# A change to a kernel

A Trainium2 kernel in Tile for eight cores. Each change is traced through the code before it is run; then its result is given, and at the end why.

## The inputs

From the reference program:

~~~python
D_MODEL = 4096
BATCH = 1
SEQ = 256
DEPTH = 1
MIX_W = D_MODEL
HEAD_DIM = 128
ATTN_W = MIX_W // 2
CONV_W = MIX_W - ATTN_W
N_ATTN_HEADS = ATTN_W // HEAD_DIM
N_CONV_GROUPS = CONV_W // HEAD_DIM
BLOCK = 256
TOPK = 3
QCHUNK = 32
CONV_WIDTH = 3
NUM_BUCKETS = 32
MAX_DISTANCE = 128
EPS = 1e-6
PROJ_W = 4 * ATTN_W + 4 * CONV_W
kernel_name = "hymba_moba_shortconv_t5bias"
_drawn_inputs = setup_float32
def setup_float32(seed: int = 0) -> dict:
    key = jax.random.key(0)
    ks = jax.random.split(key, 8)
    x = jax.random.normal(ks[0], (BATCH, SEQ, D_MODEL), jnp.float32)
    norm_gain = 1.0 + 0.02 * jax.random.normal(ks[1], (DEPTH, D_MODEL), jnp.float32)
    w_in = jax.random.normal(ks[2], (DEPTH, D_MODEL, PROJ_W), jnp.float32) * D_MODEL ** -0.5
    conv_w = jax.random.normal(ks[3], (DEPTH, CONV_WIDTH, CONV_W), jnp.float32) * CONV_WIDTH ** -0.5
    w_out = jax.random.normal(ks[4], (DEPTH, ATTN_W + CONV_W, D_MODEL), jnp.float32) * (ATTN_W + CONV_W) ** -0.5
    rel_bias = 0.5 * jax.random.normal(ks[5], (NUM_BUCKETS, N_ATTN_HEADS), jnp.float32)
    final_gain = 1.0 + 0.02 * jax.random.normal(ks[6], (D_MODEL,), jnp.float32)
    return {"x": x, "norm_gain": norm_gain, "w_in": w_in, "conv_w": conv_w,
            "w_out": w_out, "rel_bias": rel_bias, "final_gain": final_gain}
def setup_float32(seed=0):
    import zlib
    import numpy as np
    out = dict(_drawn_inputs(seed))
    spreads = {}
    factors = {'norm_gain': 3.477, 'final_gain': 7.926, 'rel_bias': 5.913}
    for name, (base, spread) in spreads.items():
        noise = np.random.default_rng([zlib.crc32(name.encode()), seed]).standard_normal(out[name].shape)
        drawn = base * np.exp(spread * noise) if base else spread * noise
        out[name] = jnp.asarray(drawn.astype(out[name].dtype))
    for name, factor in factors.items():
        out[name] = (out[name] * factor).astype(out[name].dtype)
    return out
def setup_inputs():
    return {k: jnp.asarray(v).astype(jnp.bfloat16) for k, v in setup_float32(0).items()}
~~~

## The kernel

This version passes the check below.

~~~python
import math
import numpy as np
import concourse.bass as bass
from concourse import mybir
from concourse.masks import make_identity
AX = ("core_a", "core_b", "hbm")
F32 = mybir.dt.float32
U16 = mybir.dt.uint16
BF = mybir.dt.bfloat16
ALU = mybir.AluOpType
ACT = mybir.ActivationFunctionType
EPS = 1e-6
D = 4096
NEG = -1e30
def input_shard_spec():
    return {
        "w_out": (None, None, AX),
        "conv_w": (None, None, AX),
        "rel_bias": (None, AX),
        "final_gain": (AX,),
    }
def _bucket(n):
    n = np.maximum(n, 0)
    nf = np.maximum(n, 1).astype(np.float32)
    large = 16 + (np.log(nf / np.float32(16)) / np.float32(math.log(8.0)) * np.float32(16)).astype(np.int32)
    return np.where(n < 16, n, np.minimum(large, 31))
def _onehot():
    t = np.zeros((33, 384), np.float32)
    for i in range(384):
        d = 255 - i
        if d >= 0:
            t[int(_bucket(np.array([d]))[0]), i] = 1.0
        else:
            t[32, i] = 1.0
    return t
def kernel(tc, ins, outs):
    nc = tc.nc
    import ml_dtypes
    x = ins["x"][0, :, :]
    w_in = ins["w_in"][0, :, :].rearrange("(j p e) (s c) -> p j e s c", p=128, e=2, s=8)
    w_out = ins["w_out"][0, :, :].rearrange("(kt p) c -> p kt c", p=128)
    out = outs[0]
    onehot_d = nc.inline_tensor(_onehot().astype(ml_dtypes.bfloat16), name="onehot_tab")
    with (
        tc.sbuf_pool(name="const", bufs=1) as cst,
        tc.sbuf_pool(name="xp", bufs=1) as xp,
        tc.sbuf_pool(name="wp", bufs=16) as wp,
        tc.sbuf_pool(name="wk", bufs=1) as wk,
        tc.psum_pool(name="ps", bufs=1) as ps,
        tc.tile_pool(name="dr", bufs=1, space=bass.MemoryType.DRAM) as dr,
    ):
        def bank(tag, shape=None, dtype=F32):
            return ps.tile(shape or [128, 512], dtype, name=f"ps_{tag}", tag=tag)
        ev_a = wk.tile([128, 8, 512], BF, name="ev_a")
        ev_c = [wk.tile([128, 8, 256], BF, name=f"ev_c{i}") for i in range(2)]
        CUT = ((0, 256), (256, 512))
        ev_t = [[wk.tile([128, 8, CUT[i][1] - CUT[i][0]], U16, name=f"ev_t{t}{i}") for i in range(2)] for t in range(2)]
        ev_x = [wk.tile([128, 8, 258], U16, name=f"ev_x{g}") for g in range(2)]
        ev_s = [wk.tile([128, 8, 4 + 2 * t], U16, name=f"ev_s{t}") for t in range(2)]
        lands = [ev_x[0], ev_x[1], ev_a, ev_c[0], ev_c[1]] + ev_t[0] + ev_t[1] + ev_s
        ET = mybir.EngineType
        with (
            tc.collective(replica_groups=[list(range(8))], shared_outs=[e[:] for e in lands], sems=11) as cc,
            tc.manual_schedule(engines={ET.PE, ET.Activation, ET.DVE, ET.SP, ET.Pool}),
        ):
            sem_x = cc.sems[:2]
            sem_a, sem_c0, sem_c1 = cc.sems[2:5]
            sem_t = cc.sems[5:9]
            sem_s = cc.sems[9:]
            def gather(dst, src, sem):
                inc = cc.remote_dma_broadcast_einops(dst[:], src[:], remote_sem=sem, repeat="R p f -> S p R f")
                cc.wait_inc(sem, inc, acquire=[dst[:]])
            NL = 8
            x_sb = [xp.tile([128, 2, 256], BF, name=f"x{j}") for j in range(NL)]
            def load_x(eng, j):
                eng.dma_start(out=x_sb[j][:], in_=x[:, j * 256:(j + 1) * 256].rearrange("(t p) c -> p t c", p=128))
            load_x(nc.scalar, 0)
            ng_r = cst.tile([16, 256], BF, name="ng_r")
            nc.scalar.dma_start(out=ng_r[:], in_=ins["norm_gain"][0, :].rearrange("(a b) -> a b", b=256))
            load_x(nc.scalar, 1)
            pid = nc.sync.partition_id()
            x_own = xp.tile([128, 2, 256], BF, name="x_own")
            ng_o = cst.tile([2, 256], BF, name="ng_o")
            w1 = []
            for j in range(16):
                wt = wp.tile([128, 2, 4, 256], BF, name="w", tag="w")
                for a in range(2):
                    if j == 0 and a == 0:
                        for hf in (slice(0, 2), slice(2, 4)):
                            nc.sync.dma_start(out=wt[:, a, hf], in_=w_in[:, j, a, hf, bass.ds(pid * 256, 256)])
                        continue
                    nc.sync.dma_start(out=wt[:, a], in_=w_in[:, j, a, 0:4, bass.ds(pid * 256, 256)])
                    if a == 0 and 0 < j < NL - 1:
                        load_x(nc.sync, j + 1)
                    if j == 2 and a == 0:
                        nc.sync.dma_start(out=x_own[:], in_=x.rearrange("p (g c) -> p g c", g=4)[bass.ds((pid % 2) * 128, 128), 2:4, bass.ds((pid // 2) * 256, 256)])
                        nc.sync.dma_start(out=ng_o[:], in_=ins["norm_gain"][0, :].rearrange("(g c) -> g c", g=4)[2:4, bass.ds((pid // 2) * 256, 256)])
                w1.append(wt)
            zeros = cst.tile([128, 512], BF, name="zeros")
            nc.vector.memset(zeros[:], 0.0)
            ones_b = cst.tile([128, 128], BF, name="ones_b")
            nc.vector.memset(ones_b[:], 1.0)
            epst = cst.tile([128, 1], F32, name="epst")
            nc.vector.memset(epst[:], EPS)
            ident = cst.tile([128, 128], BF, name="ident")
            make_identity(nc, ident[:])
            identf = cst.tile([128, 128], F32, name="identf")
            make_identity(nc, identf[:])
            warm = cst.tile([128, 1], F32, name="warm")
            nc.scalar.activation(warm[:], epst[:], ACT.Sqrt)
            tab = cst.tile([33, 2], BF, name="tab")
            nc.vector.memset(tab[32:33, :], NEG)
            nc.gpsimd.dma_start(out=tab[0:32, :], in_=ins["rel_bias"][:, :])
            oh = cst.tile([33, 384], BF, name="oh")
            nc.gpsimd.dma_start(out=oh[:], in_=onehot_d[:, :])
            cw_r = cst.tile([6, 128], BF, name="cw_r")
            nc.gpsimd.dma_start(out=cw_r[:], in_=ins["conv_w"][0, :, :].rearrange("j (i c) -> (j i) c", c=128))
            wm = bank("b0")
            def spin(n, cols):
                for _ in range(n):
                    nc.tensor.matmul(wm[:, 0:cols], zeros[:, 0:128], zeros[:, 0:cols], start=True, stop=True)
            spin(5, 512)
            pg = bank("b1", [128, 16], F32)
            nc.tensor.transpose(pg[:], ng_r[:].bitcast(F32), identf[0:16, 0:16])
            gT = cst.tile([128, 32], F32, name="gT")
            nc.vector.tensor_copy(gT[:], pg[:].bitcast(BF))
            q_ps = bank("a0")
            k_ps = bank("a1")
            v_ps = bank("a2")
            z_ps = bank("a3")
            ssq = cst.tile([128, NL, 2], F32, name="ssq")
            snd_x = [wk.tile([128, 258], U16, name=f"snd_x{g}") for g in range(2)]
            gO = cst.tile([128, 4], F32, name="gO")
            xT = []
            def flip(src, tag, dst, gain, accs, first):
                tp = bank(tag, [128, 2, 128], F32)
                for t in range(2):
                    nc.tensor.transpose(tp[:, t, :], src[:, t, :].bitcast(F32), identf[:])
                tv = tp[:].bitcast(BF).rearrange("p t (c e) -> p e (t c)", e=2)
                if first:
                    for e in range(2):
                        nc.vector.tensor_scalar(out=dst[:, e, :], in0=tv[:, e, :], scalar1=gain[:, e:e + 1], scalar2=None, op0=ALU.mult)
                else:
                    nc.vector.tensor_tensor(out=dst, in0=tv, in1=gain.unsqueeze(2).to_broadcast([128, 2, 256]), op=ALU.mult)
                for t in range(2):
                    sq = wk.tile([128, 256], BF, name="sqj", tag="sqj", bufs=2)
                    nc.scalar.activation(sq[:], src[:, t, :], ACT.Square, accum_out=accs[t])
            def transp(j):
                xt = xp.tile([128, 2, 256], BF, name=f"xT{j}")
                flip(x_sb[j], "b2" if j % 2 == 0 else "b3", xt[:], gT[:, 2 * j:2 * j + 2], [ssq[:, j, t:t + 1] for t in range(2)], j == 0)
                xT.append(xt)
            def share_own(g):
                if g == 0:
                    po = bank("b1", [128, 2], F32)
                    nc.tensor.transpose(po[:], ng_o[:].bitcast(F32), identf[0:2, 0:2])
                    nc.vector.tensor_copy(gO[:], po[:].bitcast(BF))
                tp = bank("b0", [128, 128], F32)
                nc.tensor.transpose(tp[:], x_own[:, g, :].bitcast(F32), identf[:])
                nc.vector.tensor_tensor(
                    out=snd_x[g][:, 0:256].bitcast(BF).rearrange("p (e c) -> p e c", e=2), in0=tp[:].bitcast(BF).rearrange("p (c e) -> p e c", e=2),
                    in1=gO[:, 2 * g:2 * g + 2].unsqueeze(2).to_broadcast([128, 2, 128]), op=ALU.mult)
                sq = wk.tile([128, 256], BF, name="sqj", tag="sqj", bufs=2)
                nc.scalar.activation(sq[:], x_own[:, g, :], ACT.Square, accum_out=snd_x[g][:, 256:258].bitcast(F32))
                gather(ev_x[g], snd_x[g], sem_x[g])
            def mov(j, e):
                if j < NL:
                    return xT[j][:, e, :].rearrange("p (t c) -> p t c", t=2)
                g, q = (j - NL) // 4, (j - NL) % 4
                return ev_x[g][:, 2 * q:2 * q + 2, e * 128:(e + 1) * 128].bitcast(BF)
            def mm1(j, a):
                    wt = w1[j]
                    kt = 2 * j + a
                    st, sp = kt == 0, kt == 31
                    xa = mov(j, a)
                    for s, p in ((0, q_ps), (1, k_ps), (3, z_ps)):
                        for i in range(2):
                            nc.tensor.matmul(p[:, i * 256:(i + 1) * 256].rearrange("p (t c) -> p t c", t=2), wt[:, a, s, i * 128:(i + 1) * 128], xa, start=st and i == 0, stop=sp and i == 1, skip_group_check=True)
                    for t in range(2):
                        nc.tensor.matmul(v_ps[:, t * 256:(t + 1) * 256], xa[:, t, :], wt[:, a, 2, :], start=st and t == 0, stop=sp and t == 1, skip_group_check=True)
            def conv_taps():
                pc = bank("b1", [128, 6], BF)
                nc.tensor.transpose(pc[:], cw_r[:], ident[0:6, 0:6])
                nc.vector.tensor_copy(cw[:], pc[:])
            def bias_row():
                rp = bank("b0", [2, 384])
                nc.tensor.matmul(rp[:], tab[:], oh[:], start=True, stop=True)
                nc.vector.tensor_copy(rs[:], rp[:])
                nc.gpsimd.dma_start(out=rowd[:, :], in_=rs[:])
                for h in range(2):
                    nc.gpsimd.dma_start(out=skew[h, :].rearrange("(p c) -> p c", c=384), in_=rowd[h:h + 1, :].broadcast_to([128, 384]))
            def load_bias():
                for h in range(2):
                    band = skew[h, 127:127 + 128 * 383].rearrange("(p c) -> p c", c=383)
                    nc.gpsimd.dma_start(out=bias[:, h, 0:128], in_=band[:, 128:256])
                    nc.gpsimd.dma_start(out=bias[:, h, 128:384], in_=band[:, 0:256])
            cw = cst.tile([128, 6], F32, name="cw")
            rs = cst.tile([2, 384], BF, name="rs")
            rowd = dr.tile([2, 384], BF, name="rowd")
            skew = dr.tile([2, 128 * 384], BF, name="skew")
            bias = cst.tile([128, 2, 384], BF, name="bias")
            rstd = cst.tile([128, 2], F32, name="rstd")
            rhi = cst.tile([128, 2], BF, name="rhi")
            rhf = cst.tile([128, 2], F32, name="rhf")
            rlo = cst.tile([128, 2], F32, name="rlo")
            dg = cst.tile([128, 2, 2, 128], BF, name="dg")
            rb = cst.tile([128, 256], F32, name="rb")
            rbh = cst.tile([128, 256], F32, name="rbh")
            rbq = cst.tile([128, 256], F32, name="rbq")
            transp(0)
            spin(3, 128)
            transp(1)
            for j in range(16):
                mm1(j, 0)
                if 0 < j < NL - 1:
                    transp(j + 1)
                if j in (3, 5):
                    share_own((j - 3) // 2)
                if j == 4:
                    conv_taps()
                if j == 2:
                    bias_row()
                if j == 6:
                    load_bias()
                if j == 13:
                    tot = cst.tile([128, 2], F32, name="tot")
                    tot2 = cst.tile([128, 2, 2], F32, name="tot2")
                    nc.vector.tensor_reduce(out=tot[:], in_=ssq[:].rearrange("p j t -> p t j"), axis=mybir.AxisListType.X, op=ALU.add)
                    for g in range(2):
                        nc.vector.tensor_reduce(out=tot2[:, g, :], in_=ev_x[g][:, :, 256:258].bitcast(F32).rearrange("p (q t) o -> p t (q o)", t=2), axis=mybir.AxisListType.X, op=ALU.add)
                        nc.vector.tensor_tensor(out=tot[:], in0=tot[:], in1=tot2[:, g, :], op=ALU.add)
                    nc.scalar.activation(rstd[:], tot[:], ACT.Sqrt, scale=1.0 / D, bias=epst[:])
                    nc.scalar.activation(warm[:], rstd[:, 0:1], ACT.Exp)
                    nc.vector.reciprocal(rstd[:], rstd[:])
                    nc.vector.tensor_copy(rhi[:], rstd[:])
                    nc.vector.tensor_copy(rhf[:], rhi[:])
                    nc.vector.tensor_tensor(out=rlo[:], in0=rstd[:], in1=rhf[:], op=ALU.subtract)
                    for h, half in enumerate((rhf, rlo)):
                        for t in range(2):
                            nc.vector.tensor_scalar(out=dg[:, h, t, :], in0=ident[:], scalar1=half[:, t:t + 1], scalar2=None, op0=ALU.mult)
                if j == 15:
                    rbp = bank("b0", [128, 256])
                    for h in range(2):
                        nc.tensor.matmul(rbp[:], ones_b[:], dg[:, h].rearrange("p t c -> p (t c)"), start=h == 0, stop=h == 1)
                    nc.vector.tensor_copy(rb[:], rbp[:])
                    nc.scalar.mul(rbq[:], rbp[:], 128 ** -0.5)
                    nc.scalar.mul(rbh[:], rbp[:], 0.5)
                mm1(j, 1)
            w2 = {}
            for s in (7, 6, 4, 5):
                for c in range(4):
                    wt = wp.tile([128, 8, 256], BF, name="w", tag="w")
                    j0 = 8 * (c // 2)
                    nc.sync.dma_start(out=wt[:], in_=w_in[:, j0:j0 + 8, c % 2, s, bass.ds(pid * 256, 256)])
                    w2[s, c] = wt
            fg = cst.tile([128, 512], BF, name="fg")
            nc.sync.dma_start(out=fg[:], in_=ins["final_gain"][:].rearrange("(o c) -> o c", o=1).broadcast_to([128, 512]))
            xres = xp.tile([128, 2, 512], BF, name="xres")
            nc.sync.dma_start(out=xres[:], in_=x.rearrange("(t p) c -> p t c", p=128)[:, :, bass.ds(pid * 512, 512)])
            wo = []
            for c in range(8):
                wt = xp.tile([128, 4, 512], BF, name=f"wo{c}")
                wo.append(wt)
            def load_wo(c):
                if c < 4:
                    src = w_out[:, 4 * c:4 * c + 4, :]
                else:
                    i, half = (c - 4) // 2, (c - 4) % 2
                    src = w_out[:, 16 + 8 * half:24 + 8 * half, :].rearrange("p (r i) c -> p i r c", i=2)[:, i]
                nc.sync.dma_start(out=wo[c][:], in_=src)
            for c in range(6):
                load_wo(c)
            def bc(tile):
                return tile[:].unsqueeze(1).to_broadcast([128, 2, 256])
            def v3(p):
                return p[:].rearrange("p (i c) -> p i c", i=2)
            def proj(p, s, i, alone=False):
                for kt in range(32):
                    c, jj = kt // 8, kt % 8
                    nc.tensor.matmul(
                        p[:, i * 256:(i + 1) * 256].rearrange("p (t c) -> p t c", t=2), w2[s, c][:, jj, i * 128:(i + 1) * 128], mov(8 * (c // 2) + jj, c % 2),
                        start=kt == 0 and (alone or i == 0), stop=kt == 31 and (alone or i == 1), skip_group_check=True)
            qT = wk.tile([128, 2, 256], BF, name="qT")
            kT = wk.tile([128, 2, 256], BF, name="kT")
            vS = wk.tile([128, 2, 256], BF, name="vS")
            zh = wk.tile([128, 2, 256], F32, name="zh")
            th = wk.tile([128, 2, 256], F32, name="th", tag="th")
            sz = wk.tile([128, 2, 256], F32, name="sz", tag="sz")
            nc.vector.tensor_tensor(out=qT[:], in0=v3(q_ps), in1=bc(rbq), op=ALU.mult)
            nc.vector.tensor_tensor(out=kT[:], in0=v3(k_ps), in1=bc(rb), op=ALU.mult)
            for t in range(2):
                nc.scalar.mul(vS[:, t, :], v_ps[:, t * 256:(t + 1) * 256], rstd[:, t:t + 1])
            nc.vector.tensor_tensor(out=zh[:], in0=v3(z_ps), in1=bc(rbh), op=ALU.mult)
            zc_ps = bank("b1")
            proj(zc_ps, 7, 0)
            mix_a = wk.tile([128, 512], BF, name="mix_a")
            p_sb = [wk.tile([128, 384], BF, name=f"p{h}") for h in range(2)]
            pT = [wk.tile([128, 384], BF, name=f"pT{h}") for h in range(2)]
            for h in range(2):
                s_ps = bank("a0" if h == 0 else "a1", [128, 384])
                nc.tensor.matmul(s_ps[:, 0:128], qT[:, h, 0:128], kT[:, h, 0:128], start=True, stop=False, skip_group_check=True)
                nc.tensor.matmul(s_ps[:, 128:384], qT[:, h, 128:256], kT[:, h, :], start=False, stop=True, skip_group_check=True)
                lg = wk.tile([128, 384], F32, name=f"lg{h}", tag=("zct", "g1")[h])
                nc.vector.tensor_tensor(out=lg[:], in0=s_ps[:], in1=bias[:, h, :], op=ALU.add)
                for t in range(2):
                    sl = slice(0, 128) if t == 0 else slice(128, 384)
                    nm = wk.tile([128, 1], F32, name=f"nm{h}{t}")
                    sm = wk.tile([128, 1], F32, name=f"sm{h}{t}")
                    nc.vector.reduce_max(nm[:], lg[:, sl], axis=mybir.AxisListType.X, negate=True)
                    nc.scalar.activation(p_sb[h][:, sl], lg[:, sl], ACT.Exp, bias=nm[:], accum_out=sm[:])
                    nc.vector.reciprocal(sm[:], sm[:])
                    nc.vector.tensor_scalar(out=p_sb[h][:, sl], in0=p_sb[h][:, sl], scalar1=sm[:], scalar2=None, op0=ALU.mult)
            proj(zc_ps, 7, 1)
            zch = wk.tile([128, 2, 256], F32, name="zch", tag="zch")
            zct = wk.tile([128, 2, 256], F32, name="zct", tag="zct")
            g1 = wk.tile([128, 2, 256], F32, name="g1", tag="g1")
            nc.scalar.activation(th[:], zh[:], ACT.Tanh)
            nc.vector.scalar_tensor_tensor(out=sz[:], in0=th[:], scalar=1.0, in1=zh[:], op0=ALU.add, op1=ALU.mult)
            c_ps = bank("b2")
            proj(c_ps, 6, 0)
            pt_ps = bank("a2", [128, 2, 384], BF)
            for h in range(2):
                for i in range(3):
                    nc.tensor.transpose(pt_ps[:, h, i * 128:i * 128 + 128], p_sb[h][:, i * 128:(i + 1) * 128], ident[:])
            for h in range(2):
                nc.vector.tensor_copy(pT[h][:], pt_ps[:, h, :])
            nc.vector.tensor_tensor(out=zch[:], in0=v3(zc_ps), in1=bc(rbh), op=ALU.mult)
            nc.scalar.activation(zct[:], zch[:], ACT.Tanh)
            nc.scalar.activation(warm[:], rstd[:, 0:1], ACT.Sqrt)
            nc.vector.scalar_tensor_tensor(out=g1[:], in0=zct[:], scalar=1.0, in1=zch[:], op0=ALU.add, op1=ALU.mult)
            nc.vector.tensor_tensor(out=g1[:], in0=g1[:], in1=bc(rb), op=ALU.mult)
            proj(c_ps, 6, 1)
            o_ps = bank("a3", [128, 2, 256])
            for h in range(2):
                nc.tensor.matmul(o_ps[:, h, :], vS[:, 0, h * 128:(h + 1) * 128], pT[h][:, 0:256], start=h == 0, stop=False, skip_group_check=True)
                nc.tensor.matmul(o_ps[:, h, 128:256], vS[:, 1, h * 128:(h + 1) * 128], pT[h][:, 256:384], start=False, stop=h == 1, skip_group_check=True)
            nc.vector.tensor_tensor(out=mix_a[:].rearrange("p (h c) -> p h c", h=2), in0=o_ps[:], in1=sz[:], op=ALU.mult)
            gather(ev_a, mix_a, sem_a)
            c1 = wk.tile([128, 2, 256], F32, name="c1", tag="c1")
            nc.vector.tensor_tensor(out=c1[:], in0=v3(c_ps), in1=bc(rb), op=ALU.mult)
            nc.vector.tensor_tensor(out=c1[:], in0=c1[:], in1=bc(rb), op=ALU.mult)
            hc_ps = bank("b3")
            for i in range(2):
                proj(hc_ps, 4, i)
            u = wk.tile([128, 2, 258], F32, name="u")
            nc.vector.memset(u[:, :, 0:2], 0.0)
            nc.vector.tensor_tensor(out=u[:, :, 2:258], in0=v3(hc_ps), in1=c1[:], op=ALU.mult)
            y = wk.tile([128, 2, 256], F32, name="y")
            for i in range(2):
                nc.vector.tensor_scalar(out=y[:, i, :], in0=u[:, i, 0:256], scalar1=cw[:, i:i + 1], scalar2=None, op0=ALU.mult)
                for jj in (1, 2):
                    nc.vector.scalar_tensor_tensor(out=y[:, i, :], in0=u[:, i, jj:jj + 256], scalar=cw[:, 2 * jj + i:2 * jj + i + 1], in1=y[:, i, :], op0=ALU.mult, op1=ALU.add)
            nc.vector.tensor_tensor(out=y[:], in0=y[:], in1=g1[:], op=ALU.mult)
            mix_c = [wk.tile([128, 256], BF, name=f"mix_c{i}") for i in range(2)]
            for i in range(2):
                bp = bank("b0" if i == 0 else "b1")
                proj(bp, 5, i, True)
                nc.vector.tensor_tensor(out=mix_c[i][:], in0=bp[:, i * 256:(i + 1) * 256], in1=y[:, i, :], op=ALU.mult)
                nc.vector.memset(wo[6 + i][:, 0, 0:1], 0.0)
                load_wo(6 + i)
                gather(ev_c[i], mix_c[i], (sem_c0, sem_c1)[i])
            def outp(p, t, lo, n, resid, kts):
                if resid and 0 in kts:
                    nc.tensor.matmul(p, ident[:], xres[:, t, lo:lo + n], start=True, stop=False, skip_group_check=True)
                for kt in kts:
                    r, i = (kt % 16) // 2, kt % 2
                    if kt < 16:
                        lhs = ev_a[:, r, i * 256 + t * 128:i * 256 + (t + 1) * 128]
                    else:
                        i, r = (kt - 16) // 8, kt % 8
                        lhs = ev_c[i][:, r, t * 128:(t + 1) * 128]
                    nc.tensor.matmul(p, lhs, wo[kt // 4][:, kt % 4, lo:lo + n], start=kt == 0 and not resid, stop=kt == 31, skip_group_check=True)
            o_bank = {}
            PIECES = (((0, 256, False, 0), (256, 512, False, 1)), ((0, 256, False, 0), (256, 384, False, None), (384, 512, True, 1)))
            def head(t, i):
                lo, hi, resid, _ = PIECES[t][i]
                o_bank[t, i] = bank(("a0", "a1", "a2", "a3", "b3")[2 * t + i], [128, hi - lo])
                outp(o_bank[t, i][:], t, lo, hi - lo, resid, range(0, 16))
            junk = wk.tile([128, 384], BF, name="junk")
            snd_s = [wk.tile([128, 4 + 2 * t], U16, name=f"snd_s{t}") for t in range(2)]
            snd = [[wk.tile([128, CUT[i][1] - CUT[i][0]], U16, name=f"snd{t}{i}") for i in range(2)] for t in range(2)]
            def part(t, i):
                lo, hi, resid, g = PIECES[t][i]
                n = hi - lo
                oo = o_bank[t, i]
                outp(oo[:], t, lo, n, resid, range(16 if t else 28, 32))
                if not resid:
                    hs = wk.tile([128, n], F32, name=f"hs{t}{i}", tag=("c1", "zch")[i % 2])
                    nc.vector.tensor_tensor(out=hs[:], in0=oo[:], in1=xres[:, t, lo:hi], op=ALU.add)
                    oo = hs
                nc.scalar.activation(junk[:, 0:n], oo[:], ACT.Square, accum_out=snd_s[t][:, 2 * i:2 * i + 2].bitcast(F32))
                if i == len(PIECES[t]) - 1:
                    gather(ev_s[t], snd_s[t], sem_s[t])
                k = lo // 256
                nc.vector.tensor_tensor(out=snd[t][k][:, lo - 256 * k:hi - 256 * k].bitcast(BF), in0=oo[:], in1=fg[:, lo:hi], op=ALU.mult)
                if g is not None:
                    gather(ev_t[t][g], snd[t][g], sem_t[2 * t + g])
            def inv_rms(t):
                fs = wk.tile([128, 1], F32, name=f"fs{t}")
                nc.vector.tensor_reduce(out=fs[:], in_=ev_s[t][:].bitcast(F32), axis=mybir.AxisListType.XY, op=ALU.add)
                nc.scalar.activation(fs[:], fs[:], ACT.Sqrt, scale=1.0 / D, bias=epst[:])
                nc.vector.reciprocal(fs[:], fs[:])
                return fs
            def finish(t, fs, cuts):
                for i, r0, r1, eng in cuts:
                    n = r1 - r0
                    res = wp.tile([128, 4, 256], BF, name="w", tag="w")
                    src = ev_t[t][i][:, r0:r1, :].bitcast(BF)
                    if eng is nc.vector:
                        nc.vector.tensor_scalar(out=res[:, 0:n, :], in0=src, scalar1=fs[:], scalar2=None, op0=ALU.mult)
                    else:
                        nc.scalar.mul(res[:, 0:n, :], src, fs[:])
                    (nc.sync if eng is nc.vector else nc.scalar).dma_start(
                        out=out[0, t * 128:(t + 1) * 128, 512 * r0:512 * r1].rearrange("p (r c) -> p r c", c=512)[:, :, CUT[i][0]:CUT[i][1]], in_=res[:, 0:n, :])
            V, S = nc.vector, nc.scalar
            cuts = ((0, 0, 2, V), (0, 2, 4, V), (0, 4, 8, S), (1, 0, 4, V), (1, 4, 6, V), (1, 6, 8, S))
            head(0, 0)
            head(0, 1)
            for i in range(2):
                lo, hi, resid, _ = PIECES[0][i]
                outp(o_bank[0, i][:], 0, lo, hi - lo, resid, range(16, 28))
            part(0, 0)
            part(0, 1)
            fs0 = inv_rms(0)
            finish(0, fs0, cuts[:4])
            for i in range(3):
                head(1, i)
                part(1, i)
            finish(0, fs0, ((1, 4, 8, V),))
            finish(1, inv_rms(1), cuts)
~~~

## The check

Each version is built for the chip and then run in the instruction-level simulator with its race detector on. The run must end, and the outputs must be finite and agree with the reference within bounds. A version can fail by a data race, a semaphore race, a deadlock, NaN or inf, wrong values, a read of memory that it has not written, or a refusal by the build. The simulator fills memory that was never written with NaN and refuses most reads of bytes that still belong to an earlier tile. Tile gives a tile its slot at its first write; tiles of one tag take their slots in the order in which the code first writes them, while other ready work may be reordered; a deadlock over slots is found when the kernel is built.

## Change 1, to the kernel above

~~~diff
--- before.py
+++ after.py
@@ -325,7 +325,6 @@
                 nc.vector.tensor_copy(pT[h][:], pt_ps[:, h, :])
             nc.vector.tensor_tensor(out=zch[:], in0=v3(zc_ps), in1=bc(rbh), op=ALU.mult)
             nc.scalar.activation(zct[:], zch[:], ACT.Tanh)
-            nc.scalar.activation(warm[:], rstd[:, 0:1], ACT.Sqrt)
             nc.vector.scalar_tensor_tensor(out=g1[:], in0=zct[:], scalar=1.0, in1=zch[:], op0=ALU.add, op1=ALU.mult)
             nc.vector.tensor_tensor(out=g1[:], in0=g1[:], in1=bc(rb), op=ALU.mult)
             proj(c_ps, 6, 1)
@@ -387,7 +386,7 @@
                     hs = wk.tile([128, n], F32, name=f"hs{t}{i}", tag=("c1", "zch")[i % 2])
                     nc.vector.tensor_tensor(out=hs[:], in0=oo[:], in1=xres[:, t, lo:hi], op=ALU.add)
                     oo = hs
-                nc.scalar.activation(junk[:, 0:n], oo[:], ACT.Square, accum_out=snd_s[t][:, 2 * i:2 * i + 2].bitcast(F32))
+                nc.scalar.activation(junk[:, 0:n], oo[:], ACT.Square, scale=1.0 / 64, accum_out=snd_s[t][:, 2 * i:2 * i + 2].bitcast(F32))
                 if i == len(PIECES[t]) - 1:
                     gather(ev_s[t], snd_s[t], sem_s[t])
                 k = lo // 256
@@ -397,8 +396,7 @@
             def inv_rms(t):
                 fs = wk.tile([128, 1], F32, name=f"fs{t}")
                 nc.vector.tensor_reduce(out=fs[:], in_=ev_s[t][:].bitcast(F32), axis=mybir.AxisListType.XY, op=ALU.add)
-                nc.scalar.activation(fs[:], fs[:], ACT.Sqrt, scale=1.0 / D, bias=epst[:])
-                nc.vector.reciprocal(fs[:], fs[:])
+                nc.gpsimd.tensor_scalar(out=fs[:], in0=fs[:], scalar1=EPS, scalar2=-0.5, op0=ALU.add, op1=ALU.pow)
                 return fs
             def finish(t, fs, cuts):
                 for i, r0, r1, eng in cuts:
~~~

### Trace

1. The diff, hunk by hunk.
- Hunk 1 removes `nc.scalar.activation(warm[:], rstd[:, 0:1], ACT.Sqrt)`, a write of `warm` [128,1] and a read of `rstd`.
- Hunk 2 adds `scale=1.0 / 64` to the Square in `part`. It touches `junk`, `oo` (PSUM bank or `hs`) and `snd_s[t]`.
- Hunk 3 replaces a ScalarE Sqrt and a VectorE reciprocal on `fs` [128,1] F32 with one `nc.gpsimd.tensor_scalar`, add EPS then pow -0.5, in place in SBUF.

2. Hunk 1: does anything read `warm`? Its writers are the first Sqrt after `memset(epst)`, the Exp at j == 13, and the removed line. No line reads `warm`, so no data is lost. The line only brought the sqrt table set in early. After the change the remaining ScalarE functions are Tanh, Square, mul (copy) and no Sqrt past j == 13. The Trainium skill's ScalarE page says the compiler back end places a table load before each activation that needs one, and cheap functions sit in every set. No wait hangs on the line by hand, since Tile makes the semaphores. Closed.

3. Hunk 2 arithmetic. Square computes func(scale * in), so each element is (v/64)^2 = v^2/4096. D = 4096, so the accumulated sum is already sum/D. The bias is left at its default as before. The value 1/64 is a power of two, so the scaling is exact. Does every contribution pass through this line? `part(0,0)`, `part(0,1)` write columns 0:2 and 2:4 of `snd_s[0]` (4 U16). `part(1,0..2)` write 0:2, 2:4, 4:6 of `snd_s[1]` (6 U16). All five use the same scaled call. The earlier `flip` and `share_own` Squares feed `tot`, whose Sqrt keeps `scale=1.0 / D`, and are not altered. Consistent.

4. `junk` changes magnitude only and is never read. PSUM operand `oo` for `part(1,2)` (resid True, bank b3, columns 0:128) is read by ScalarE as before; an immediate scale adds no operand.

5. Hunk 3 arithmetic. `tensor_reduce` over `ev_s[t]` bitcast to F32, [128, 8, 2] for t = 0 and [128, 8, 3] for t = 1, gives sum/D. Then (sum/D + EPS)^-0.5 equals the old reciprocal of sqrt(sum/D + EPS). The argument is at least 1e-6, so the power is finite. No NaN arises.

6. Is the operand legal on GpSimd? `fs` is a `wk` tile in SBUF, not PSUM, so the PSUM prohibition does not bite. The operand is F32, with two immediate scalars and ops add, pow. Is pow available in the Pool's `tensor_scalar`? The Trainium skill does not say which ALU ops Pool runs; `ALU.pow` is a tensor_scalar ALU op named in the same `AluOpType`, and nothing printed forbids it on that engine. A residue of risk stays here.

7. Ordering of `fs`: DVE writes it in `tensor_reduce`, Pool reads and overwrites it, then DVE and ScalarE read it as `scalar1=fs[:]` and as the scale in `nc.scalar.mul`. Tile tracks RAW and WAW by tile access and emits a wait across engines. The in-place element is one per partition, each partition read and written by its own Q7 core, so cores do not cross. `fs0` is read again by the late `finish(0, fs0, ((1, 4, 8, V),))`; its distinct names `fs0`, `fs1` give distinct slots under bufs=1.

8. Does Pool's place in its queue create a cycle? `ET.Pool` is in `manual_schedule`, so Pool keeps program order. Which Pool work precedes `inv_rms(0)`? The printed Pool instructions are the bias loads; the issuing engine of the remote broadcasts and of `cc.wait_inc` is not printed. Suppose gathers issue on Pool: in program order before `inv_rms(0)` come the gathers of `ev_s[0]` and `ev_t[0][0]`, `ev_t[0][1]`, whose sends need only `part(0, *)` results. Those do not need `fs0`. After it come `part(1, i)` sends, which then wait for Pool's pow, which waits for `ev_s[0]` from every core. Each core sends `snd_s[0]` before blocking, so all eight reach it. Pool delays the t = 1 sends but no loop closes. `inv_rms(1)` follows all t = 1 sends likewise.

9. Slots: the `res` tiles of tag w number and order are unchanged, and no new tile is made. DVE already blocked at `tensor_reduce` on `ev_s[0]` before, so its order is unaltered.

10. Weighing: the scaling moves 1/D exactly into the Square, and the table warm-up is dead data. The riskiest new access is Pool's in-place read-modify of `fs`, closed by Tile's dependency on `fs` from the DVE `tensor_reduce` and towards `scalar1=fs[:]`. The remaining doubt is pow on Pool at build. The forecast is a pass.

Verdict before the run: it passes the check (chance of passing: 85 in 100).

### Result

The version was refused by the build.

~~~text
AssertionError: tensor_scalar on nc.gpsimd: op0=add and op1=pow must each be one of bypass, add, subtract, mult, max, min, is_equal, is_gt, is_ge, is_le, is_lt, the Pool engine's TENSOR_SCALAR op set (neuron-cc: NCC_IXCG966 "Instruction engine check failed (Pool)"; a bit-vector op pair is a Vector-engine-only form there, NCC_IBIR766). not_equal and the bit-vector ops run on nc.vector.tensor_scalar; divide, pow, mod and abs_max on neither engine's tensor_scalar
~~~

## Why change 1 failed

Another version passed the same check. Against the failing version:

~~~diff
--- before.py
+++ after.py
@@ -106,6 +106,8 @@
             make_identity(nc, ident[:])
             identf = cst.tile([128, 128], F32, name="identf")
             make_identity(nc, identf[:])
+            mhalf = cst.tile([128, 1], F32, name="mhalf")
+            nc.vector.memset(mhalf[:], -0.5)
             warm = cst.tile([128, 1], F32, name="warm")
             nc.scalar.activation(warm[:], epst[:], ACT.Sqrt)
             tab = cst.tile([33, 2], BF, name="tab")
@@ -386,7 +388,7 @@
                     hs = wk.tile([128, n], F32, name=f"hs{t}{i}", tag=("c1", "zch")[i % 2])
                     nc.vector.tensor_tensor(out=hs[:], in0=oo[:], in1=xres[:, t, lo:hi], op=ALU.add)
                     oo = hs
-                nc.scalar.activation(junk[:, 0:n], oo[:], ACT.Square, scale=1.0 / 64, accum_out=snd_s[t][:, 2 * i:2 * i + 2].bitcast(F32))
+                nc.scalar.activation(junk[:, 0:n], oo[:], ACT.Square, accum_out=snd_s[t][:, 2 * i:2 * i + 2].bitcast(F32))
                 if i == len(PIECES[t]) - 1:
                     gather(ev_s[t], snd_s[t], sem_s[t])
                 k = lo // 256
@@ -395,8 +397,9 @@
                     gather(ev_t[t][g], snd[t][g], sem_t[2 * t + g])
             def inv_rms(t):
                 fs = wk.tile([128, 1], F32, name=f"fs{t}")
-                nc.vector.tensor_reduce(out=fs[:], in_=ev_s[t][:].bitcast(F32), axis=mybir.AxisListType.XY, op=ALU.add)
-                nc.gpsimd.tensor_scalar(out=fs[:], in0=fs[:], scalar1=EPS, scalar2=-0.5, op0=ALU.add, op1=ALU.pow)
+                ms = wk.tile([128, 8, 2 + t], F32, name=f"ms{t}")
+                nc.vector.tensor_scalar(out=ms[:], in0=ev_s[t][:].bitcast(F32), scalar1=1.0 / D, scalar2=EPS, op0=ALU.mult, op1=ALU.add, accum_out=fs[:])
+                nc.gpsimd.tensor_tensor(out=fs[:], in0=fs[:], in1=mhalf[:], op=ALU.pow)
                 return fs
             def finish(t, fs, cuts):
                 for i, r0, r1, eng in cuts:
~~~

The fault is the operand pair in `nc.gpsimd.tensor_scalar(out=fs[:], in0=fs[:], scalar1=EPS, scalar2=-0.5, op0=ALU.add, op1=ALU.pow)`. The message states the deciding rule. On Pool each op of a `tensor_scalar` must be one of bypass, add, subtract, mult, max, min and five comparisons. `ALU.add` is in that set and `ALU.pow` is not. The message adds that pow is accepted by "neither engine's tensor_scalar", so the instruction form is at fault, and a move to VectorE would not cure it. The first `inv_rms` call, `fs0 = inv_rms(0)`, already emits the line, so no schedule or data matters.

The third hunk removes the refused form. `nc.vector.tensor_scalar` now takes only mult and add, with `accum_out=fs[:]`, and the power becomes `nc.gpsimd.tensor_tensor(out=fs[:], in0=fs[:], in1=mhalf[:], op=ALU.pow)`. The first hunk supplies its exponent, a tile `mhalf` [128,1] set to -0.5 on VectorE. Pow stays on Pool in a form that the build accepted, so the refusal is cured, not silenced. If EPS is added per element, it counts 16 times for t = 0 and 24 times for t = 1, at most 2.4e-5 in all; how the accumulator treats it is not printed.

On a chip. The build refuses this version, so no program exists and nothing reaches a chip.

The trace in hindsight. Step 6 went wrong. It asked the right question, "Is pow available in the Pool's `tensor_scalar`?", and answered it with "nothing printed forbids it on that engine", leaving only a residue of risk. It also called pow "a tensor_scalar ALU op", which nothing supported. A name in `AluOpType` does not show that an instruction takes it. The printed kernel shows `ALU.pow` nowhere but the added line, and its own `tensor_scalar` calls use only `ALU.mult`, on `nc.vector`. So both the op and the engine were new to this form. Step 10 named the doubt but ranked it below the data access, which was sound.

Two smaller slips stand. Step 2 lists the later ScalarE functions without Exp, though the softmax runs `ACT.Exp` after j == 13. Step 8 says the printed Pool instructions are the bias loads; `tab`, `oh`, `cw_r`, `rowd` and `skew` transfers are on Pool too. Neither changes the result. The scaling arithmetic of steps 3 and 5 holds; it was not run.

To carry over. When a change fuses steps into a `tensor_scalar` with an op that the kernel uses nowhere else, or moves it to `nc.gpsimd`, check both ops against the set that this instruction accepts on that engine. Here pow is refused in `tensor_scalar` on Pool and on VectorE, yet built in a Pool `tensor_tensor`.
